# A change to a kernel

A Trainium2 kernel in raw Bass. Each change is traced through the code before it is run; then its result is given, and at the end why.

## The inputs

From the reference program:

~~~python
D_MODEL = 1024
BATCH = 1
SEQ = 256
DEPTH = 2
GRID_W = 64
CTX_LEN = 256
N_HEADS_A = 4
DH_A = 64
DV_A = 2 * DH_A
WIDTH_A = N_HEADS_A * DV_A
N_HEADS_B = 4
DK_B = 64
DV_B = 64
WIDTH_BK = N_HEADS_B * DK_B
WIDTH_B = N_HEADS_B * DV_B
FN_GROUPS = 4
FN_GROUP_DIM = 64
WIDTH_C = FN_GROUPS * FN_GROUP_DIM
MIX_WIDTH = WIDTH_A + WIDTH_B + WIDTH_C
PROJ_SIZES = (WIDTH_A, WIDTH_A, WIDTH_A, WIDTH_BK, WIDTH_BK, WIDTH_BK, WIDTH_B, WIDTH_B, WIDTH_C)
PROJ_WIDTH = 3 * WIDTH_A + 3 * WIDTH_BK + 2 * WIDTH_B + WIDTH_C
D_FF = 2816
CONV_W = 3
Q_BLOCK = 128
CHUNK = 64
ROPE_BASE = 10000.0
EPS = 1e-6
N_MIXERS = 2
CONV_EXPAND = 2
CONV_WIDTH = D_MODEL * CONV_EXPAND
CONV_K = 3
HEAD_DIM = 64
HEADS_PER_GROUP = D_MODEL // HEAD_DIM
DILATED_GROUPS = ((128, 1), (512, 4), (2048, 16))
N_GROUPS = len(DILATED_GROUPS)
ATTN_WIDTH = HEADS_PER_GROUP * HEAD_DIM
QKV_COLS = N_GROUPS * 3 * ATTN_WIDTH
BLOCK = 128
N_BUCKETS = 32
MAX_DISTANCE = 2048
N_CONV_LAYERS = (DEPTH + 1) // 2
def setup_inputs(seed=0):
    out = dict(first_inputs(seed))
    for name, value in second_inputs(seed + 1).items():
        if name != "x":
            out[name + "_2"] = value
    return out
def setup_inputs(seed=0):
    import zlib
    import numpy as np
    out = dict(_drawn_inputs(seed))
    spreads = {}
    factors = {'lam_qk': 4.407,
     'subln_w': 3.04,
     'hgrn_norm_w': 6.316,
     'conv_b': 4.745,
     'attn_norm_2': 2.802,
     'attn_q_gain_2': 6.793,
     'attn_k_gain_2': 6.529}
    for name, (base, spread) in spreads.items():
        noise = np.random.default_rng([zlib.crc32(name.encode()), seed]).standard_normal(out[name].shape)
        drawn = base * np.exp(spread * noise) if base else spread * noise
        out[name] = __import__('jax').numpy.asarray(drawn.astype(out[name].dtype))
    for name, factor in factors.items():
        out[name] = (out[name] * factor).astype(out[name].dtype)
    return out
~~~

## The kernel

This version passes the check below. Parts that the changes do not touch are left out, as marked.

~~~python
import math
from contextlib import ExitStack
import numpy as np
import concourse.bass as bass
from concourse import mybir
F32 = mybir.dt.float32
F32R = mybir.dt.float32r
U8 = mybir.dt.uint8
ALU = mybir.AluOpType
ACT = mybir.ActivationFunctionType
AX = mybir.AxisListType
P = 128
DM = 1024
KT = DM // P
SEQ = 256
NT = 4
# ... lines 17 to 23 left out
NG = 3
NH = 16
LEVELS = 8
BANKS = 8
SLOTS = 3
# ... lines 29 to 34 left out
def scan_matrices():
    u, tau = np.arange(P)[:, None], np.arange(P)[None, :]
    out = np.zeros((P, 2, 9, P), np.float32)
    for level in range(1, LEVELS):
# ... lines 39 to 45 left out
def level_masks():
    s, t = np.arange(P)[:, None], np.arange(P)[None, :]
    out = np.zeros((P, 2, LEVELS, P), np.float32)
    out[:, 0, 0] = out[:, 1, 0] = s == t
    for level in range(1, LEVELS):
# ... lines 51 to 75 left out
def constants():
# ... lines 77 to 79 left out
    scale = 1.0 / math.sqrt(SEQ * 64)
    both = np.concatenate([np.cos(ang), np.sin(ang)], axis=1) * scale
    dft_seq = both.reshape(2, P, 512).transpose(1, 0, 2).reshape(P, -1).astype(np.float32)
# ... lines 83 to 91 left out
    wide = np.concatenate([ident, ident[::-1], sel.reshape(P, -1), means, dft_seq, dft_cos, dft_sin, rotate_matrix(), cos, sin,
# ... lines 93 to 102 left out
    return np.ascontiguousarray(wide), level_masks(), hot, tab
class Signal:
    def __init__(self, sem, keys):
        self.sem = sem
        self.count = {k: i + 1 for i, k in enumerate(keys)}
    def after(self, key):
        return self.count[key]
# ... lines 110 to 112 left out
    def one(self):
        self.n += 1
        return 1
def program(nc, A, wide_c, mask_c, hot_c, tab_c, out):
    ctx = ExitStack()
    def sb(name, cols, dt=F32, rows=P):
        return ctx.enter_context(nc.sbuf_tensor(name, [rows, cols], dt))
    def sem(name):
        return ctx.enter_context(nc.semaphore(name))
    with ctx:
        def at_top(name, cols, dt, above):
            return nc.alloc_sbuf_tensor_at(name, [P, cols], dt, offset=top + 4 * above)
        top = (nc.sbuf_top - 4 * (SLOTS * SLOT + 2 * KT * 512)) // 32 * 32
        ring = at_top("weights", SLOTS * SLOT, F32, 0)
        ring_lo = at_top("weights_low", SLOTS * SLOT, F32R, 0)
        ht_hi = at_top("normed_t_high", KT * 512, F32R, SLOTS * SLOT)
        ht_lo = at_top("normed_t_low", KT * 512, F32R, SLOTS * SLOT + KT * 512)
        ht_r = at_top("mixer_scratch", KT * 512, F32, SLOTS * SLOT)
        ht_b = at_top("mixer_scratch_2", KT * 512, F32, SLOTS * SLOT + KT * 512)
        ring_hi = sb("weights_high", HIGH * SLOT, F32R)
        res = sb("residual", NT * DM)
        arena = sb("arena", 12288)
        mg = sb("merge_and_gates", 6144)
        scr = sb("scratch", 3840)
        wide = sb("wide_consts", 128 * 4 + 128 + 1024 + 256 + 128 + 512 + 2304)
        masks = sb("level_masks_sb", 2 * LEVELS * P, U8)
# ... lines 139 to 142 left out
        ps = ctx.enter_context(nc.psum_tensor("acc", [P, BANKS, 512], F32))
        RES = res[:, :].rearrange("p (t n) -> p t n", t=NT)
# ... lines 145 to 147 left out
        XS = mg[:, 0:4096].rearrange("p (t n) -> p t n", t=NT)
# ... lines 149 to 155 left out
        VA = arena[:, 0:2048].rearrange("p (t n) -> p t n", t=NT)
        GL = arena[:, 2048:4096].rearrange("p (t n) -> p t n", t=NT)
        IH = arena[:, 4096:5120].rearrange("p (t n) -> p t n", t=NT)
        GH = arena[:, 5120:6144].rearrange("p (t n) -> p t n", t=NT)
        UF = arena[:, 6144:7168].rearrange("p (t n) -> p t n", t=NT)
        QA = arena[:, 7168:9216].rearrange("p (h n) -> p h n", h=NH_A)
        KA = arena[:, 9216:11264].rearrange("p (h n) -> p h n", h=NH_A)
        QH = arena[:, 11264:12288].rearrange("p (k n) -> p k n", k=2)
        HF = arena[:, 0:FT * 512].rearrange("p (f n) -> p f n", f=FT)
        YC = arena[:, 0:ET * SEQ].rearrange("p (f n) -> p f n", f=ET)
        QK2 = arena[:, :].rearrange("p (g a h n) -> p g a h n", g=NG, a=2, h=8)
        at = [0]
# ... lines 168 to 173 stand in the diff
        means = part(wide, 128)
        dft_seq = part(wide, 1024).rearrange("p (k n) -> p k n", k=2)
        dft_cos, dft_sin, rot = part(wide, 128), part(wide, 128), part(wide, 128)
        cosT, sinT = part(wide, 256), part(wide, 256)
        m0 = at[0]
        SM = part(wide, 2304).rearrange("p (d l n) -> p d l n", d=2, l=9)
        BIAS = wide[:, m0:m0 + 2304].rearrange("p (b g n) -> p b g n", b=3, g=NG)
        MASK = masks[:, :].rearrange("p (d l n) -> p d l n", d=2, l=LEVELS)
        pos = [0]
        def sm(n):
            return part(small, n, pos)
        ssq, rstd, EPS_COL = sm(4), sm(4), sm(1)
        modt = sm(128).rearrange("p (l m k s) -> p l m k s", l=2, m=4, k=KT)
        csil = sm(16).rearrange("p (s k) -> p s k", s=2)
# ... lines 188 to 204 left out
        KTT = scr[:, 2048:2560].rearrange("p (b q n) -> p b q n", b=2, q=2)
        ACC = scr[:, 2560:3584].rearrange("p (d a h n) -> p d a h n", d=2, a=2, h=2)
        ST = scr[:, 3584:3840].rearrange("p (d q n) -> p d q n", d=2, q=2)
# ... lines 208 to 214 left out
        AT = arena[:, 6144:7168].rearrange("p (b n) -> p b n", b=2)
# ... lines 216 to 218 left out
        cond = cond_t[:, :].rearrange("p (k s) -> p k s", k=KT)
# ... lines 220 to 224 left out
        LG = scr[:, 0:1536].rearrange("p (b g n) -> p b g n", b=2, g=NG)
        E3 = scr[:, 1536:3072].rearrange("p (b n) -> p b n", b=2)
        Y2 = ht_r[:, 0:2048].rearrange("p (t n) -> p t n", t=2)
        YT2 = mg[:, 0:2048].rearrange("p (k n) -> p k n", k=KT)
        hot = res[0:32 + NG, 0:384]
        tabx = res[0:32 + NG, 384:384 + NG * NH]
        vec = res[0:NG * NH, 512:512 + 384]
        vec_d = nc.dram_tensor("bias_rows", [NG * NH, 384], F32, kind="Internal").ap()
        slot_in = [sem(f"slot_in{i}") for i in range(SLOTS)]
        slot_part = sem("slot_read_part_way")
        read_at, parts_read = [], [0]
# ... lines 236 to 241 stand in the diff
        s_wf = sem("fnet_in")
        s_gb = sem("gate_bias_in")
        s_fw = sem("final_weight_in")
        s_vec = sem("bias_rows_out")
        s_hot = sem("hot_in")
        s_bias = [sem(f"bias_in{i}") for i in range(3)]
        s_out = sem("result_out")
        vector_step, scalar_step, pool_step = sem("vector_step"), sem("scalar_step"), sem("pool_step")
        def S(name, keys):
            return Signal(sem(name), keys)
        NORMS = [("n1", 0), ("n2", 0), ("n1", 1), ("n2", 1), ("fn", 0), ("cn", 0), ("an", 0)]
        def norm_tiles(N):
            return range(NT) if N in (("n1", 0), ("n2", 0), ("n1", 1)) else range(2, NT)
        nk = [(N, t) for N in NORMS for t in norm_tiles(N)]
        squared = S("row_squares", nk)
        row_scale = S("row_scale", nk)
        scaled = S("scaled", [k for k in nk if k[0] != ("fn", 0)])
        res_new = S("residual_new", [("w_out", 0), ("w_down", 0), ("w_out", 1), ("w_down", 1), ("final", 0)])
        s_silu, c_ready = sem("silu_of_c"), sem("c_ready")
# ... lines 261 to 320 left out
        col = {"c": column(as_rows(A["c"].rearrange("a n -> (a n)")), 8), "cc": column(as_rows(A["c_ctx"]), 8)}
        for li in range(DEPTH):
            col["b_ada", li] = column(as_rows(A["b_ada"][li, :]), 48)
            col["n1", li] = column(as_rows(A["norm1_w"][li, :]), 8)
            col["n2", li] = column(as_rows(A["norm2_w"][li, :]), 8)
            col["subln", li] = column(A["subln_w"][li:li + 1, :], 1)
            for j in range(3):
                col["cw", li, j] = column(as_rows(A["conv_w"][li, j, :]), 2 * FT)
            col["cb", li] = column(as_rows(A["conv_b"][li, :]), 2 * FT)
        col["cn", 0] = column(as_rows(A["conv_norm_2"][0, :]), 8)
        col["an", 0] = column(as_rows(A["attn_norm_2"][0, :]), 8)
        for j in range(3):
            col["cw2", j] = column(as_rows(A["conv_w_2"][0, j, :]), ET)
        col["gain", 0] = column(A["attn_q_gain_2"][0, :, :], NG, True)
        col["gain", 1] = column(A["attn_k_gain_2"][0, :, :], NG, True)
        NCOL = ncol[0]
        assert NCOL <= 568
        small_ins = [(lam_rows.rearrange("p l a n -> p (l a n)"), A["lam_qk"].rearrange("l a n -> (l a n)").partition_broadcast(P)),
                     (hw.rearrange("p l n -> p (l n)"), A["hgrn_norm_w"].rearrange("l n -> (l n)").partition_broadcast(P))]
        for src, c, r, m, halves in col_loads:
            if halves:
                small_ins += [(rows[r:r + m, c, 0:64], src), (rows[r:r + m, c, 64:128], src)]
            else:
                small_ins.append((rows[r:r + m, c, :], src))
        def pcol(key, j=0):
            return cols[:, col[key] + j:col[key] + j + 1]
        def slot(n, t=None):
            return (ring if t is None else t)[:, (n % SLOTS) * SLOT:(n % SLOTS + 1) * SLOT]
# ... lines 349 to 362 left out
        def owed(N):
            return {"n1": 2 * N[1], "n2": 2, "cn": 2, "an": 2}[N[0]]
# ... lines 365 to 368 left out
        def plan_ada(li, n):
            by_columns(("ada", li, n), A["w_ada"][li, :, :], 256 * n)
# ... lines 371 to 375 left out
        for li in range(DEPTH):
            W = A["w_in"][li, :, :]
# ... lines 378 to 384 left out
            for c in range(2):
                for h in range(2):
                    by_rows(("w_out", li, c, h), A["w_out"][li, :, :], 512 * h, 4, 512 * c)
            for f2 in range(FT // 2):
                for a in range(2):
                    by_columns(("w_up", li, f2, a), A["w_up"][li, :, :], DFF * a + 256 * f2)
                    for lj in fill(("w_up", li), 2 * f2 + a):
                        plan_ada(*lj)
            for c in range(2):
                for r0, nrow in DOWN:
                    by_rows(("w_down", li, c, r0), A["w_down"][li, :, :], P * r0, nrow, 512 * c)
        C_IN = (1, 2, 3, 0)
        for e in range(ET // 2):
            for q in C_IN:
                by_columns(("c_in", e, q), A["conv_w_in_2"][0, :, :], CEXP * q + 256 * e)
        C_OUT = [(4 * i, 4) for i in range(ET // 4)]
        for c in range(2):
            for r0, nrow in C_OUT:
                by_rows(("c_out", c, r0), A["conv_w_out_2"][0, :, :], P * r0, nrow, 512 * c)
        W = A["attn_w_in_2"][0, :, :]
# ... lines 405 to 413 left out
        for c in range(2):
            for h in range(2):
                by_rows(("a_out", c, h), A["attn_w_out_2"][0, :, :], 512 * h, 4, 512 * c)
# ... lines 417 to 421 left out
        for li in range(DEPTH):
# ... lines 423 to 435 left out
        def full_after(key):
            return finished[key]
# ... lines 438 to 468 left out
        block = ctx.enter_context(nc.Block())
        @block.tensor
        def _(pe):
# ... lines 472 to 496 left out
            def release(part_way=None):
                if part_way is None:
# ... lines 499 to 503 left out
            def norm(N):
                first = True
                for k in range(KT):
                    o = open_group((N, k))
                    for t in norm_tiles(N):
                        if first:
                            pe.wait_ge(scaled.sem, scaled.after((N, t)))
                        last = pe.transpose(o[:, cols_of(t)], XS[:, t, k * P:(k + 1) * P], ident)
                    first = False
                    last.then_inc(full, 1)
            def wait_normed(N):
                pe.wait_ge(ht_done.sem, ht_done.after((N, KT - 1)))
            def ada(li, n):
                wh, wl = halves(weights(("ada", li, n)), KT)
                o = open_group(("ada", li, n))
                for k in range(KT):
                    pe.matmul(o[0:4, 0:256], cond[:, k, :], wh[:, k, :], start=(k == 0), stop=False)
                    last = pe.matmul(o[0:4, 0:256], cond[:, k, :], wl[:, k, :], start=False, stop=(k == KT - 1))
                last.then_inc(full, 1)
                release()
            def ada_spread(li, n):
# ... lines 525 to 530 left out
                else:
                    o = open_group(("mc", li, n))
# ... lines 533 to 543 left out
            def tok_out(key_of, name, tiles, n_of, c_of=cols_of):
                outs = {}
                for h in range(2):
                    wh, wl = halves(weights((*name, h)), 4)
                    for t in tiles:
# ... lines 549 to 558 left out
            def w_in(li):
                live = range(NT) if li == 0 else range(2, NT)
                xcols = slice(0, 512) if li == 0 else slice(256, 512)
                wait_normed(("n1", li))
                n = 0
                def after():
                    for lj in fill(("w_in", li), n):
                        ada(*lj)
                    for lj in spread(("w_in", li), n):
                        ada_spread(*lj)
                for name, cs in (("qa", xcols), ("ka", slice(0, 512))):
                    for h in range(2):
                        w = weights(("w_in", li, name, h))
                        for m in range(2):
                            t_out((name, li, 2 * h + m), w, m, cs)
# ... lines 574 to 579 stand in the diff
                        o = open_group(("rot", name, li, h))
                        pe.matmul(o[:, 0:256], rot, X[:, h, 256:512], start=True, stop=True).then_inc(full, 1)
                for name in ("va", "ihgh"):
                    for _ in tok_out(lambda t: (name, li, t), ("w_in", li, name), range(NT),
                                     lambda t: 256 if name == "ihgh" and t not in live else 512):
                        after()
                        n += 1
                w = weights(("w_in", li, "qh", 0))
                for p in range(2):
                    t_out(("qh", li, p), w, p, xcols)
                release()
                after()
# ... lines 592 to 798 left out
            def ffn(li):
                xcols = slice(0, 512) if li == 0 else slice(256, 512)
                live = range(NT) if li == 0 else range(2, NT)
                norm(("n2", li))
                wait_normed(("n2", li))
                for f2 in range(FT // 2):
                    for a in range(2):
                        w = weights(("w_up", li, f2, a))
                        for j in range(2):
                            t_out(("u", li, 2 * f2 + j, a), w, j, xcols)
                        release()
                        for lj in fill(("w_up", li), 2 * f2 + a):
                            ada(*lj)
# ... lines 812 to 818 stand in the diff
                o = open_group(("cols", c))
                pe.transpose(o[:, 0:n], rows[0:n, c, :], ident[0:n, 0:n]).then_inc(full, 1)
            pe.wait_ge(c_ready, 1)
            for n in range(9):
                for lj in fill("start", n):
                    ada(*lj)
                for lj in spread("start", n):
                    ada_spread(*lj)
            for li in range(DEPTH):
                norm(("n1", li))
                w_in(li)
                fourier(li)
# ... lines 831 to 834 left out
            norm(("cn", 0))
# ... lines 836 to 846 left out
            norm(("an", 0))
# ... lines 848 to 918 left out
                        last = pe.matmul(o[:, 0:64], E3[:, u % 2, c:c + P], V2[:, g, kt, h * 64:(h + 1) * 64],
                                         start=(j == 0), stop=(j == len(blocks) - 1))
                    last.then_inc(full, 1)
            for u in range(U - 8, U):
                pe.wait_ge(*taken_after(("o2", u)))
            for k in range(KT):
                o = open_group(("yT", k))
                for t in range(2):
                    last = pe.matmul(o[:, t * P:(t + 1) * P], Y2[:, t, k * P:(k + 1) * P], flip, start=True, stop=True)
                last.then_inc(full, 1)
            rows_twice(("a_out",), (2, 3), cols_of)
# ... lines 930 to 942 stand in the diff
                sp.dma_start(slot(n)[:, 0:k * m].rearrange("p (k n) -> p k n", k=k), src).then_inc(slot_in[n % SLOTS], 16)
            for c in range(2):
                for t in range(2):
                    sp.wait_ge(*taken_after(("a_out", c, 2 + t)))
                    sp.dma_start(out[0, t * P:(t + 1) * P, c * 512:(c + 1) * 512],
                                 RES[:, 2 + t, c * 512:(c + 1) * 512]).then_inc(s_out, 16)
            sp.wait_ge(s_out, 64)
        @block.gpsimd
        def _(pool):
            line = Line()
            def root(dst, mean):
                pool.tensor_scalar(dst, mean, EPS, None, ALU.add).then_inc(pool_step, line.one())
                pool.wait_ge(pool_step, line.n)
                return pool.tensor_tensor(dst, dst, minus_half[:, 0:mean.shape[1]], ALU.pow)
            def pow_norm(N):
                for t in norm_tiles(N):
                    pool.wait_ge(squared.sem, squared.after((N, t)))
# ... lines 960 to 979 left out
            def gate_bias(li, g):
                row = A["b_ada"][li, (2 + 3 * g) * DM:(3 + 3 * g) * DM]
# ... lines 982 to 987 left out
            pool.dma_start(wf, A["w_fnet"][0, :, :].rearrange("(f p) n -> p f n", p=P)).then_inc(s_wf, 16)
            for li in range(DEPTH):
                pow_norm(("n1", li))
# ... lines 991 to 995 left out
                if li == 0:
                    gate_bias(1, 0)
                    pool.dma_start(lb_rows, A["lb_param"].rearrange("l d n -> l (d n)").partition_broadcast(P)).then_inc(s_lb, 16)
                    pool.dma_start(wf, A["w_fnet"][1, :, :].rearrange("(f p) n -> p f n", p=P)).then_inc(s_wf, 16)
            pool.dma_start(GB[:, 0, :], A["final_norm_w"].partition_broadcast(P)).then_inc(s_fw, 16)
            pow_norm(("fn", 0))
            pool.dma_start(hot, hot_c).then_inc(s_hot, 16)
            pool.dma_start(tabx[0:32, :], A["rel_bias_2"]).then_inc(s_hot, 16)
            pool.dma_start(tabx[32:32 + NG, :], tab_c).then_inc(s_hot, 16)
            pow_norm(("cn", 0))
            pool.wait_ge(*taken_after("vec"))
            pool.dma_start(vec_d, vec).then_inc(s_vec, 16)
            pool.wait_ge(s_vec, 16)
            pow_norm(("an", 0))
            for h in range(NH):
                if h >= 3:
                    pool.wait_ge(b_max.sem, b_max.after((h - 3, 1)))
                src = bass.AP(tensor=vec_d.tensor, offset=h * 384, ap=[[1, P], [NH * 384, NG], [1, 256]])
                pool.dma_start(BIAS[:, h % 3, :, :], src).then_inc(s_bias[h % 3], 16)
            for b in range(3):
                pool.wait_ge(s_bias[b], 16 * len(range(b, NH, 3)))
# ... lines 1017 to 1022 stand in the diff
                act.activation(dst, bank(key, n), ACT.Copy).then_inc(taken_of(key), 1)
            next_slot = [0]
            def split_next():
                n = next_slot[0]
                if n == len(plan):
                    return
                next_slot[0] += 1
                used = plan[n][1].shape[1] * plan[n][1].shape[2]
                act.wait_ge(slot_in[n % SLOTS], 16 * (n // SLOTS + 1))
# ... lines 1032 to 1039 stand in the diff
                    elif N == ("an", 0):
                        act.wait_ge(*taken_after(("c_out", 1, 3)))
                        act.wait_ge(*taken_after(("c_out", 0, 3)))
# ... lines 1043 to 1052 stand in the diff
                    act.wait_ge(full, full_after((N, k)))
                    if k >= 2:
                        act.wait_ge(ht_done.sem, ht_done.after((N, k - 2)))
                    x, v = bank((N, k)), n_t[:, k % 2, :]
                    if N[0] in ("n1", "n2"):
                        m = 0 if N[0] == "n1" else 2
                        if 0 in norm_tiles(N):
                            act.activation(v[:, 0:256], x[:, 0:256], ACT.Identity, scale=nscale[:, k, 1:2],
                                           bias=modt[:, N[1], m, k, 1:2]).then_inc(scalar_step, line.one())
                        act.activation(v[:, 256:512], x[:, 256:512], ACT.Identity, scale=nscale[:, k, 0:1],
                                       bias=modt[:, N[1], m, k, 0:1]).then_inc(taken_of((N, k)), 1)
                    else:
                        act.activation(v[:, 256:512], x[:, 256:512], ACT.Copy, scale=pcol(N, k)).then_inc(taken_of((N, k)), 1)
                for n in range(owed(N)):
                    split_next()
# ... lines 1068 to 1071 left out
            def w_in(li):
                lo = 0 if li == 0 else 256
                if li:
                    act.wait_ge(lb_abs, 1)
                    act.activation(lb_rows[:, 1, :], lb_rows[:, 0, :], ACT.Abs).then_inc(scalar_step, line.one())
                    act.wait_ge(scalar_step, line.n)
                    act.activation(lb_rows[:, 1, :], lb_rows[:, 1, :], ACT.Exp, scale=-1.0).then_inc(scalar_step, line.one())
                    act.wait_ge(scalar_step, line.n)
                    act.activation(lb_rows[:, 1, :], lb_rows[:, 1, :], ACT.Ln, bias=1.0).then_inc(lb_exp, 1)
                for n, (name, h, _) in enumerate(W_IN):
                    if name in ("qa", "ka"):
                        X, l0 = (QA, lo) if name == "qa" else (KA, 0)
# ... lines 1084 to 1089 stand in the diff
                        for t in range(NT):
                            key = ("ihgh", li, t)
                            act.wait_ge(full, full_after(key))
                            if li == 0 or t >= 2:
                                act.activation(GH[:, t, :], bank(key)[:, 256:512], ACT.Silu).then_inc(scalar_step, line.one())
                            act.activation(IH[:, t, :], bank(key)[:, 0:256], ACT.Copy).then_inc(taken_of(key), 1)
                    elif name == "qh":
                        for p in range(2):
                            evict(("qh", li, p), QH[:, p, lo:512], 512 - lo)
                    elif name == "uf":
                        for t in (range(NT) if li == 0 else range(2, NT)):
                            evict(("uf", li, t), UF[:, t, :], 256)
# ... lines 1102 to 1110 left out
                for t in range(NT):
                    act.activation(SP[:, t, :], SP[:, t, :], ACT.Exp, scale=-1.0).then_inc(scalar_step, line.one())
# ... lines 1113 to 1115 left out
                if li:
# ... lines 1117 to 1120 left out
                    for t in range(NT):
                        act.activation(BG[:, t, :], BG[:, t, :], ACT.Exp, scale=-1.0).then_inc(scalar_step, line.one())
# ... lines 1123 to 1173 left out
            def attention(li):
# ... lines 1175 to 1177 left out
                for st in range(U + 3):
                    if st < U:
# ... lines 1180 to 1187 left out
                        for c in range(2):
                            ins = act.activation(E2[:, u % 2, c, 0:n], bank(("s", li, u, c), n), ACT.Exp, scale=0.125,
# ... lines 1190 to 1198 left out
                    if 0 <= st - 2 < U:
# ... lines 1200 to 1206 left out
                        act.activation(ON[:, u % 2, :], bank(("av", li, u), P), ACT.Square,
                                       scale=1.0 / math.sqrt(128.0), accum_out=ossq[:, b]).then_inc(o_sq.sem, 1)
                    if 0 <= st - 3 < U:
# ... lines 1210 to 1212 left out
                        act.activation(MT[:, h, cols_of(t)], bank(("oT", li, u), P), ACT.Copy,
                                                           scale=pcol(("subln", li))).then_inc(taken_of(("oT", li, u)), 1)
                    yield
            def split_rows(X, key, n, r0, nrow, lo, last_read=None):
                b = 4 * (n % 2)
                if n == 0 and last_read is not None:
# ... lines 1219 to 1222 left out
            def ffn(li):
                norm(("n2", li))
# ... lines 1225 to 1231 left out
                for f2 in range(FT // 2):
                    for a in range(2):
                        for j in range(2):
# ... lines 1235 to 1239 left out
                            act.activation(FC[:, j, a, 0:w], bank(key, w), ACT.Identity, scale=pcol(("cw", li, 1), a * FT + f),
# ... lines 1241 to 1255 left out
                    part_rows(n)
                    split_next()
            for c in range((NCOL + P - 1) // P):
                n = min(P, NCOL - c * P)
                evict(("cols", c), cols[:, c * P:c * P + n], n)
            act.wait_ge(*taken_after(("cols", 0)))
            act.activation(csil.rearrange("p s k -> p (s k)"), cols[:, 0:16], ACT.Silu).then_inc(s_silu, 1)
            act.wait_ge(lam_sum, 2 * DEPTH)
            act.activation(lam2, lam2, ACT.Exp).then_inc(lam_exp, 1)
            for n in range(HIGH):
                split_next()
# ... lines 1267 to 1272 stand in the diff
                fourier(li)
                weave(hgrn(li), attention(li), mixer_steps(li))
                merge_rec(li)
                act.wait_ge(*taken_after(("oT", li, len(att_units(li)) - 1)))
                for n, r0 in enumerate((0, 4)):
                    lo = 0 if li == 0 else 256
                    split_rows(MT[:, :, lo:512], ("w_out", li, 0, r0), n, r0, 4, lo)
                for n in range(2):
                    split_next()
                ffn(li)
            norm(("fn", 0))
            norm(("cn", 0))
# ... lines 1285 to 1304 left out
            norm(("an", 0))
            pend = []
            def scales_of(four):
# ... lines 1308 to 1313 left out
                for key in four:
                    n = QKEYS.index(key)
                    act.wait_ge(*taken_after(("ms", key)))
                    act.activation(RQ[:, n % 4, :], RQ[:, n % 4, :], ACT.Exp, scale=-0.5).then_inc(q_rs.sem, 1)
            for g, a, j in A_IN:
# ... lines 1319 to 1324 left out
                elif a < 2:
# ... lines 1326 to 1330 left out
                    act.activation(SQ[:, n % 2, :], bank(("qk", key)), ACT.Square, scale=0.125).then_inc(q_sq.sem, 1)
# ... lines 1332 to 1367 left out
        def _(dve):
            line = Line()
            next_slot = [0]
            def split_next():
# ... lines 1372 to 1374 left out
                next_slot[0] += 1
                used = plan[n][1].shape[1] * plan[n][1].shape[2]
                dve.wait_ge(hi_in.sem, hi_in.after(split_keys[n]))
                dve.tensor_tensor(slot(n, ring_lo)[:, 0:used], slot(n)[:, 0:used], hi_slot(n)[:, 0:used], ALU.subtract).then_inc(lo_in.sem, 1)
            def norm(N):
                m = {"n1": 0, "n2": 2}.get(N[0])
                if m is not None:
                    dve.tensor_scalar(nscale, modt[:, N[1], m + 1, :, :], 1.0, None, ALU.add).then_inc(vector_step, line.one())
                    dve.wait_ge(vector_step, line.n)
                    w8 = cols[:, col[N]:col[N] + 8].unsqueeze(2).to_broadcast([P, KT, 2])
                    dve.tensor_tensor(nscale, nscale, w8, ALU.mult).then_inc(vector_step, line.one())
                    dve.wait_ge(vector_step, line.n)
                for t in norm_tiles(N):
                    dve.wait_ge(row_scale.sem, row_scale.after((N, t)))
                    if N == ("fn", 0):
                        if t == 2:
                            dve.wait_ge(s_fw, 16)
                        done = vector_step if t == 2 else res_new.sem
                        dve.scalar_tensor_tensor(RES[:, t, :], RES[:, t, :], rstd[:, t:t + 1], GB[:, 0, :],
                                                 ALU.mult, ALU.mult).then_inc(done, line.one() if t == 2 else 1)
                    else:
                        dve.tensor_scalar(XS[:, t, :], RES[:, t, :], rstd[:, t:t + 1], None, ALU.mult).then_inc(scaled.sem, 1)
                if N == ("fn", 0):
                    return
                lo = 0 if 0 in norm_tiles(N) else 256
                for k in range(KT):
                    v = n_t[:, k % 2, lo:512]
                    dve.wait_ge(*taken_after((N, k)))
                    dve.tensor_copy(HH[:, k, lo:512], v).then_inc(vector_step, line.one())
                    dve.wait_ge(vector_step, line.n)
                    dve.tensor_tensor(HL[:, k, lo:512], v, HH[:, k, lo:512], ALU.subtract).then_inc(ht_done.sem, 1)
                for n in range(owed(N)):
                    split_next()
            seen_gb = [0]
            def ada(li, n):
# ... lines 1410 to 1419 left out
                else:
                    m = {0: 0, 1: 1, 3: 2, 4: 3}[sec]
                    key = ("mc", li, n)
# ... lines 1423 to 1427 left out
                    dve.wait_ge(*taken_after(key))
            def w_in(li):
                if li:
                    dve.wait_ge(s_lb, 16)
                    dve.tensor_tensor(lb_rows[:, 0, :], lb_rows[:, 1, :], lb_rows[:, 0, :], ALU.subtract).then_inc(lb_abs, 1)
                    dve.wait_ge(lb_exp, 1)
                    dve.scalar_tensor_tensor(lb_rows[:, 1, :], lb_rows[:, 0, :], 0.0, lb_rows[:, 1, :], ALU.min,
                                             ALU.subtract).then_inc(vector_step, line.one())
                    dve.wait_ge(vector_step, line.n)
                    dve.tensor_tensor(lb_rows[:, 0, :], lb_rows[:, 1, :], lb_rows[:, 0, :], ALU.subtract).then_inc(vector_step, line.one())
                    dve.wait_ge(vector_step, line.n)
# ... lines 1439 to 1444 stand in the diff
                                key = ("rot", name2, li, hd)
                                dve.wait_ge(full, full_after(key))
                                b = hd % 2
                                dve.tensor_tensor(rope_t[:, b, :], bank(key, 256), sinT, ALU.mult).then_inc(vector_step, line.one())
                                dve.tensor_tensor(X[:, hd, 256:512], X[:, hd, 256:512], cosT, ALU.mult).then_inc(vector_step, line.one())
                                dve.wait_ge(vector_step, line.n)
                                dve.tensor_tensor(X[:, hd, 256:512], X[:, hd, 256:512], rope_t[:, b, :], ALU.add).then_inc(taken_of(key), 1)
                    if n < len(W_IN) - 1:
                        for _ in range(2):
                            split_next()
                for lj in spread(("w_in", li), len(W_IN)):
                    ada(*lj)
                dve.wait_ge(full, full_after(("zz", li, NT - 1)))
                for t in range(NT):
# ... lines 1459 to 1462 left out
                    dve.scalar_tensor_tensor(GL[:, t, :], z, 0.0, SP[:, t, :], ALU.min,
                                             ALU.subtract).then_inc(done, line.one() if li else 1)
                    if li:
# ... lines 1466 to 1468 left out
                        dve.tensor_tensor(BG[:, t, :], GL[:, t, :], lb_rows[:, 1, :], ALU.subtract).then_inc(b_gap.sem, 1)
                    else:
                        dve.wait_ge(g_ready.sem, g_ready.after((li, t)))
                    dve.tensor_tensor(KTOK[:, t, :], GL[:, t, :], z, ALU.subtract).then_inc(taken_of(key), 1)
# ... lines 1473 to 1481 left out
            def hgrn(li):
                un = units(li)
                def gates(i):
                    d, t = un[i]
                    b = i % 2
                    if is_full(li, i):
# ... lines 1488 to 1498 left out
                        for level in range(1, LEVELS):
                            B = level_block(level)
                            for hf in range(2):
                                src = q if hf == 1 - d else KTT[:, b, :, :]
                                for p in range(2):
                                    x = XE[b][:, p, level - 1, :].rearrange("p (m h n) -> p m h n", h=2, n=B)[:, :, hf, :]
                                    y = src[:, p, :].rearrange("p (m h n) -> p m h n", h=2, n=B)[:, :, hf, :]
# ... lines 1506 to 1512 left out
                def apply(i):
# ... lines 1514 to 1533 left out
                    if is_full(li, i):
                        for par in range(2):
# ... lines 1536 to 1538 left out
                            src = bank(key, P).rearrange("p (q n) -> p q n", q=2)
                            if (d, t) in ((0, 0), (1, 1), (0, 2), (1, 3)):
                                dve.tensor_copy(o, src).then_inc(taken_of(key), 1)
                            else:
                                dve.tensor_tensor(o, src, o, ALU.add).then_inc(taken_of(key), 1)
                    if i < 6:
                        key = ("SU", li, i)
                        dve.wait_ge(full, full_after(key))
                        for p in range(2):
                            for hh in range(2):
                                r = slice(64 * hh, 64 * hh + 64)
                                dst = ST[r, d, p, :]
                                new = bank(key)[r, p * P + hh * 64:p * P + hh * 64 + 64]
                                if i < 2:
                                    ins = dve.tensor_copy(dst, new)
                                else:
                                    ins = dve.scalar_tensor_tensor(dst, dst, SE[r, b, 256 + p:257 + p], new, ALU.mult, ALU.add)
# ... lines 1556 to 1560 left out
                dve.wait_ge(s_mask, 1)
# ... lines 1562 to 1633 left out
            def add_out(name, live, c, gated, signal=None):
                for i, t in enumerate(live):
                    key = (*name, c, t)
                    dve.wait_ge(full, full_after(key))
                    r = RES[:, t, c * 512:(c + 1) * 512]
# ... lines 1639 to 1646 left out
                    if signal is not None and t == NT - 1:
# ... lines 1648 to 1650 left out
            def split_rows(X, key, n, r0, nrow, lo):
# ... lines 1652 to 1654 left out
                dve.tensor_tensor(HL[:, b:b + nrow, c], X[:, r0:r0 + nrow, :], HH[:, b:b + nrow, c], ALU.subtract).then_inc(part_lo.sem, 1)
            def ffn(li):
                norm(("n2", li))
# ... lines 1658 to 1686 left out
                    if 2 * f2 + 2 == FT:
                        for n in range(2):
                            part_rows(n)
                    for j in range(2):
                        f = 2 * f2 + j
                        dve.wait_ge(f_exp.sem, f_exp.after((li, f)))
                        dve.tensor_tensor(HF[:, f, lo:512], FC[:, j, 2, 0:w], FC[:, j, 1, 0:w], ALU.mult).then_inc(f_out.sem, 1)
                split_next()
                for n in range(2, 2 * len(DOWN)):
                    part_rows(n)
                    split_next()
# ... lines 1698 to 1705 stand in the diff
                for a in range(2):
                    dve.tensor_tensor_reduce(out=lam_tmp, in0=lam_rows[:, li, 2 * a, :], in1=lam_rows[:, li, 2 * a + 1, :],
# ... lines 1708 to 1713 stand in the diff
            for li in range(DEPTH):
                dve.tensor_tensor(neglam[:, li:li + 1], lam2[:, li, 1:2], lam2[:, li, 0:1], ALU.subtract).then_inc(vector_step, line.one())
                dve.wait_ge(vector_step, line.n)
# ... lines 1717 to 1727 stand in the diff
                for lj in spread("start", n):
                    ada(*lj)
            for li in range(DEPTH):
                norm(("n1", li))
                w_in(li)
                weave(hgrn(li), attention(li), mixer_steps(li), combine(li))
                live = range(NT) if li == 0 else range(2, NT)
                lo = 0 if li == 0 else 256
                for n, r0 in enumerate((0, 4)):
                    split_rows(MT[:, :, lo:512], ("w_out", li, 0, r0), n, r0, 4, lo)
                for n in range(2):
# ... lines 1739 to 1742 left out
            norm(("fn", 0))
            norm(("cn", 0))
# ... lines 1745 to 1777 left out
            norm(("an", 0))
# ... lines 1779 to 1783 left out
            def scale(four):
# ... lines 1785 to 1788 left out
            for g, a, j in A_IN:
                if g != "z" and a < 2:
# ... lines 1791 to 1796 left out
                    if len(pend) == 5:
                        scale(pend[:4])
                        pend = pend[4:]
                elif a == 2 and j == 0:
                    scale(pend)
# ... lines 1802 to 1804 left out
            for st in range(len(BU) + 2):
                if st < len(BU):
# ... lines 1807 to 1814 left out
                    for part_, gs in enumerate(((0, 1), (2,))):
# ... lines 1816 to 1818 left out
                        src = bank(key).rearrange("p (g n) -> p g n", g=2)[:, 0:ng, 0:n]
                        dve.scalar_tensor_tensor(LG[:, b, g0:g0 + ng, 0:n], src, 0.125,
# ... lines 1821 to 1856 left out
_INS = ["x", "c", "ctx", "c_ctx", "w_ada", "b_ada", "norm1_w", "norm2_w", "w_in", "lam_qk", "subln_w", "lb_param",
# ... lines 1858 to 1860 left out
def kernel(**inputs):
# ... lines 1862 to 1872 left out
    for name, a in zip(("wide", "masks", "hot", "tab"), constants()):
# ... lines 1874 to 1879 left out
~~~

## The check

Each version is built for the chip and then run in the instruction-level simulator with its race detector on. The run must end, and the outputs must be finite and agree with the reference within bounds. A version can fail by a data race, a semaphore race, a deadlock, NaN or inf, wrong values, a read of memory that it has not written, or a refusal by the build. The simulator fills memory that was never written with NaN and refuses most reads of bytes that still belong to an earlier tile.

## Change 1, to the kernel above

~~~diff
--- before.py
+++ after.py
@@ -168,6 +168,7 @@
         def part(t, n, pos=at):
             pos[0] += n
             return t[:, pos[0] - n:pos[0]]
+        FIRST = 4 * 128
         ident = part(wide, 128)
         flip = part(wide, 128)
         sel = part(wide, 256).rearrange("p (s n) -> p s n", s=2)
@@ -236,6 +237,7 @@
         full = sem("psum_full")
         taken = [sem(f"psum_taken{i}") for i in range(BANKS)]
         s_in, s_const = sem("residual_in"), sem("constants_in")
+        s_first = sem("first_constants_in")
         s_small, s_eps, s_mask = sem("small_in"), sem("eps_ready"), sem("masks_ready")
         s_half = sem("minus_half_ready")
         s_lb = sem("bounds_in")
@@ -574,6 +576,8 @@
                         release()
                         after()
                         n += 1
+                if li == 0:
+                    pe.wait_ge(s_const, 32)
                 for name, X in (("qa", QA), ("ka", KA)):
                     for h in range(NH_A):
                         pe.wait_ge(*taken_after((name, li, h)))
@@ -812,7 +816,7 @@
                         for lj in spread(("w_up", li), 2 * f2 + a):
                             ada_spread(*lj)
                 rows_out(("w_down", li), DOWN, live, cols_of, FT)
-            pe.wait_ge(s_const, 32)
+            pe.wait_ge(s_first, 16)
             pe.wait_ge(s_small, 16 * len(small_ins))
             for c in range((NCOL + P - 1) // P):
                 n = min(P, NCOL - c * P)
@@ -930,13 +934,16 @@
             assert read[0] == len(plan)
         @block.sync
         def _(sp):
-            sp.dma_start(wide[:, :], wide_c).then_inc(s_const, 16)
-            sp.dma_start(arena[:, 0:2 * LEVELS * P], mask_c).then_inc(s_const, 16)
-            for dst, src in small_ins:
+            sp.dma_start(wide[:, 0:FIRST], wide_c[:, 0:FIRST]).then_inc(s_first, 16)
+            for dst, src in small_ins[0::2]:
                 sp.dma_start(dst, src).then_inc(s_small, 16)
-            sp.dma_start(RES[:, 0:2, :], A["ctx"].rearrange("a (t p) n -> p (a t) n", p=P)).then_inc(s_in, 16)
-            sp.dma_start(RES[:, 2:4, :], A["x"].rearrange("a (t p) n -> p (a t) n", p=P)).then_inc(s_in, 16)
             for n, (key, src) in enumerate(plan):
+                if n == SLOTS:
+                    sp.dma_start(RES[:, 0:2, :], A["ctx"].rearrange("a (t p) n -> p (a t) n", p=P)).then_inc(s_in, 16)
+                    sp.dma_start(RES[:, 2:4, :], A["x"].rearrange("a (t p) n -> p (a t) n", p=P)).then_inc(s_in, 16)
+                if n == 8:
+                    sp.dma_start(wide[:, FIRST:], wide_c[:, FIRST:]).then_inc(s_const, 16)
+                    sp.dma_start(arena[:, 0:2 * LEVELS * P], mask_c).then_inc(s_const, 16)
                 if n >= SLOTS:
                     sp.wait_ge(*read_at[n - SLOTS])
                 _, k, m = src.shape
@@ -1017,6 +1024,8 @@
         @block.scalar
         def _(act):
             line = Line()
+            for dst, src in small_ins[1::2]:
+                act.dma_start(dst, src).then_inc(s_small, 16)
             act.wait_ge(s_eps, 1)
             def evict(key, dst, n):
                 act.wait_ge(full, full_after(key))
@@ -1032,8 +1041,8 @@
                 if n >= HIGH:
                     act.wait_ge(*read_at[n - HIGH])
                 act.activation(hi_slot(n)[:, 0:used], slot(n)[:, 0:used], ACT.Copy).then_inc(hi_in.sem, 1)
-            def norm(N):
-                for t in norm_tiles(N):
+            def squares(N, tiles=None):
+                for t in norm_tiles(N) if tiles is None else tiles:
                     if N == ("n1", 0):
                         if t == 0:
                             act.wait_ge(s_in, 32)
@@ -1043,10 +1052,13 @@
                     elif t == norm_tiles(N)[0]:
                         act.wait_ge(res_new.sem, res_new.after({("n2", 0): ("w_out", 0), ("n1", 1): ("w_down", 0), ("n2", 1): ("w_out", 1),
                                            ("fn", 0): ("w_down", 1), ("cn", 0): ("final", 0)}[N]))
-                    if N == ("n1", 0) and t == NT - 1:
-                        act.wait_ge(full, full_after(("mc", 0, 7)))
-                    act.activation(XS[:, t, :], RES[:, t, :], ACT.Square, scale=1.0 / 32.0,
+                    if t == NT - 1:
+                        act.wait_ge(squared.sem, squared.after((N, t - 1)))
+                    act.activation(XS[:, min(t, 2), :], RES[:, t, :], ACT.Square, scale=1.0 / 32.0,
                                    accum_out=ssq[:, t:t + 1]).then_inc(squared.sem, 1)
+            def norm(N):
+                if N != ("n1", 0):
+                    squares(N)
                 if N == ("fn", 0):
                     return
                 for k in range(KT):
@@ -1084,6 +1096,8 @@
                         for m in range(2):
                             evict((name, li, 2 * h + m), X[:, 2 * h + m, l0:512], 512 - l0)
                     elif name == "va" and h:
+                        if li == 0:
+                            act.wait_ge(s_mask, 1)
                         for t in range(NT):
                             evict(("va", li, t), VA[:, t, :], 512)
                     elif name == "ihgh" and h:
@@ -1267,6 +1281,8 @@
             for n in range(8):
                 ada(0, n)
                 split_next()
+                if n >= 4:
+                    squares(("n1", 0), [n - 4])
             for li in range(DEPTH):
                 norm(("n1", li))
                 w_in(li)
@@ -1439,6 +1455,9 @@
                 for n, (name, h, _) in enumerate(W_IN):
                     for lj in spread(("w_in", li), n):
                         ada(*lj)
+                    if n == 3 and li == 0:
+                        dve.wait_ge(s_const, 32)
+                        dve.tensor_copy(masks[:, :], arena[:, 0:2 * LEVELS * P]).then_inc(s_mask, 1)
                     if n == 3:
                         for name2, X in (("qa", QA), ("ka", KA)):
                             for hd in range(NH_A):
@@ -1698,8 +1717,6 @@
                     if n == len(DOWN) + 2:
                         add_out(("w_down", li), live, 0, True)
                 add_out(("w_down", li), live, 1, True, res_new)
-            dve.wait_ge(s_const, 32)
-            dve.tensor_copy(masks[:, :], arena[:, 0:2 * LEVELS * P]).then_inc(s_mask, 1)
             dve.memset(EPS_COL, EPS).then_inc(s_eps, 1)
             dve.wait_ge(s_small, 16 * len(small_ins))
             for li in range(DEPTH):
@@ -1708,6 +1725,11 @@
                                              scale=1.0, scalar=0.0, op0=ALU.mult, op1=ALU.add,
                                              accum_out=lam2[:, li, a:a + 1]).then_inc(lam_sum, 1)
                     dve.wait_ge(lam_sum, 2 * li + a + 1)
+            both = csil.rearrange("p s k -> p k s")
+            dve.wait_ge(s_silu, 1)
+            dve.tensor_copy(cond[:, :, 0:2], both).then_inc(vector_step, line.one())
+            dve.wait_ge(vector_step, line.n)
+            dve.tensor_tensor(cond[:, :, 2:4], both, cond[:, :, 0:2], ALU.subtract).then_inc(c_ready, 1)
             for n in range(HIGH):
                 split_next()
             dve.wait_ge(lam_exp, 1)
@@ -1717,11 +1739,6 @@
                 dve.tensor_scalar(neglam[:, li:li + 1], neglam[:, li:li + 1], -(0.8 - 0.6 * math.exp(-0.3 * li)), None, ALU.add).then_inc(vector_step, line.one())
             for c in range((NCOL + P - 1) // P):
                 dve.wait_ge(*taken_after(("cols", c)))
-            both = csil.rearrange("p s k -> p k s")
-            dve.wait_ge(s_silu, 1)
-            dve.tensor_copy(cond[:, :, 0:2], both).then_inc(vector_step, line.one())
-            dve.wait_ge(vector_step, line.n)
-            dve.tensor_tensor(cond[:, :, 2:4], both, cond[:, :, 0:2], ALU.subtract).then_inc(c_ready, 1)
             for n in range(9):
                 for lj in fill("start", n):
                     split_next()
~~~

### Trace

1. Hunks in order.
 - `FIRST = 4 * 128` = 512: column split of `wide`.
 - New semaphore `s_first`.
 - PE `w_in`: for `li == 0`, waits `s_const` 32 before the `rot` matmuls.
 - PE start: waits `s_first` 16 in place of `s_const` 32.
 - SP: loads `wide[:, 0:512]`, then the even `small_ins`. `RES` loads move to plan trip 3; the rest of `wide` and the masks into `arena[:, 0:2048]` move to trip 8.
 - ACT: issues the odd `small_ins`.
 - ACT: `norm` is split into `squares(N, tiles)`. The wait on `full_after(("mc", 0, 7))` is gone, the junk output becomes `XS[:, min(t, 2), :]`, and a wait on `squared` is added at t = 3. `norm` skips squares for `("n1", 0)`.
 - ACT `w_in`: waits `s_mask` before evicting VA.
 - ACT start: `squares(("n1", 0), [n - 4])` after `ada(0, n)`, for n = 4..7.
 - DVE `w_in`: `s_const` wait and mask copy at n == 3, removed from the start.
 - DVE: the `cond` build moves ahead of the `HIGH` splits.

2. Constants. `part(wide, ...)` gives ident 0:128, flip 128:256, sel 256:512, means from 512. PE's opening transposes read `ident`, covered by `s_first` 16. Does anything read past 512 before `s_const`? The first printed PE use is `rot`, behind the new wait; DVE's first is `sinT`/`cosT`, behind its wait at n == 3. Later PE constants follow the `rot` point in PE's program order, which comes after its own wait. Closed for the printed readers.

3. `s_small`. Two queues now increment it by 16 per DMA, and the waiters need `16 * len(small_ins)`. The slices 0::2 and 1::2 partition the list, so the total is reached only when every DMA has added its full 16. The Trainium skill's page on DMA warns that intermediate values say nothing about which bytes have landed; the only printed waits take the full total. DMAs issued from ACT are legal. Closed.

4. SP order. At trip 3 the `RES` loads are issued before `sp.wait_ge(*read_at[0])`, so ACT's wait for `s_in` 32 at t = 0 does not wait on ACT's own later work. At trip 8 the two constant loads are issued before the wait on `read_at[5]`, after that on `read_at[4]`. The plan entries the start loop consumes are `ada(0, n)`, read by PE before any `w_in` wait on `s_const`. No cycle: `s_const` needs slot reads 0..4, which need none of the waits on `s_const`. Closed.

5. Masks. `arena[:, 0:2048]` is VA. QA is 7168:9216 and KA is 9216:11264, so their evictions miss the staging. VA evictions wait `s_mask` 1, raised by the DVE copy out of the staging. DVE reaches trip n = 3 by way of q/k slots 0..3, without needing VA's eviction. The later `dve.wait_ge(s_mask, 1)` is still satisfied. Closed.

6. `cond`. DVE waits `s_silu` 1 earlier. ACT raises that after evicting cols, which needs PE's transposes, `s_first`, `s_small` and `s_eps`. `EPS_COL` is still set and `lam_sum` still incremented before this DVE wait. ACT's `HIGH` splits come after its wait on `lam_sum`, which DVE has already met. `vector_step` still receives its increments in DVE program order with matching `line.n`. Closed.

7. The dropped wait on `mc 0 7`. It kept t = 3's junk off `XS[:, 3, :]` until PE had finished. The junk now goes to `XS[:, 2, :]`, so ACT's t = 3 Square does not touch `XS[:, 3, :]`. DVE's scaled write of `XS[:, 3, :]` comes after `ada(*lj)` over `spread("start", n)`, and `modt` for that norm is made there. The full body of that `ada` is left out. Nothing printed shows a fault here.

8. `XS[:, 2, :]`. Its writers in one norm, taking N = `("n2", 1)`, tiles 2 and 3:
 - ACT t = 2: Square into `XS[:, min(2, 2), :]`, then `squared` + 1.
 - ACT t = 3: waits `squared.after((N, 2))`, then Square into `XS[:, min(3, 2), :]`, which is `XS[:, 2, :]` again.
 - DVE t = 2: waits `row_scale.after((N, 2))`, then `dve.tensor_scalar(XS[:, t, :], RES[:, t, :], rstd...)` into `XS[:, 2, :]`, then `scaled` + 1.
 The added wait orders ACT's two writes with each other. Does anything order ACT's second write with DVE's?

9. Follow DVE's wait. `row_scale` has one key per (N, t). Pool raises it from `pow_norm`, whose loop waits per tile: `pool.wait_ge(squared.sem, squared.after((N, t)))`. For t = 2 that is the count ACT's t = 2 Square produced. The rest of the loop body is left out, but the printed wait sits inside the per-tile loop, and the value asked for t = 2 does not include t = 3. So once `squared` reaches (N, 2), both sides are released: ACT starts t = 3's Square into `XS[:, 2, :]`, while Pool's pow leads to DVE's scaled write of the same 1024 columns. ACT's t = 3 Square waits on nothing from DVE, and DVE's t = 2 write waits on nothing that follows ACT's t = 3.

10. Would the earlier placement for `("n1", 0)` save that norm? ACT runs `ada(0, 7)`, `split_next()`, then `squares(..., [3])`. DVE goes through its start loop and then `norm(("n1", 0))`. Its t = 2 wait needs only `squared` count 3, made after `ada(0, 6)`. What DVE takes from `ada(0, 7)` precedes ACT's t = 3 Square in ACT's order, so it does not cover that Square either. The same unordered pair exists in the first norm, and again in each later one except `("fn", 0)`, where DVE writes `RES` rather than `XS`.

11. Consequence by timing. The skill's ScalarE page puts a 1024-element ACTIVATE near 1 µs, while Pool's two steps and DVE's start fall in that same stretch for later norms. If the Square lands last, PE transposes squares of tile 3 in place of tile 2's normed rows. In the old code t = 3's junk went to `XS[:, 3, :]`, which DVE wrote only after `row_scale.after((N, 3))`, itself after that Square. The `min(t, 2)` breaks that link.

12. Weighing. The loads, constants, masks and `cond` close on their waits. The remaining fault is a write by ACT and a write by DVE to `XS[:, 2, :]` with no semaphore path between them. It is present in the first norm on every schedule as a missing order, and precedes any comparison of values. Wrong values would be a second symptom only. The one doubt is the hidden tail of `pow_norm`, were it to hold back row 2 until row 3. The forecast is a data race.

Verdict before the run: it fails with a data race (chance of passing: 9 in 100).

### Result

The version failed with a data race.

~~~text
RaceCondition: Single-core race (core 0)
WRITE(merge_and_gates) without proper synchronization with prior op WRITE(merge_and_gates) which is Activation instruction #46, but this WRITE is only synchronized with Activation instructions through #45.
Prior Instruction I-12833 : ACT Activation wait:S[row_squares]>=3 out=[dt.float32@merge_and_gates_set+2048:[[6144, 128], [1, 1024]], dt.float32@small_set+3:[[364, 128], [1, 1]]] in=[dt.float32@residual_set+3072:[[4096, 128], [1, 1024]], 0, 0.03125, 0] func=ActivationFunctionType.Square  update:S[row_squares]++1
Current Instruction I-15431 : DVE TensorScalarPtr wait:S[row_scale]>=3 out=[dt.float32@merge_and_gates_set+2048:[[6144, 128], [1, 1024]]] in=[dt.float32@residual_set+2048:[[4096, 128], [1, 1024]], dt.float32@small_set+6:[[364, 128], [1, 1]]] op0=AluOpType.mult reverse0=False op1=AluOpType.bypass reverse1=False apply_transpose=False is_tensor_scalar_addr=False is_scalar_tensor_tensor=False is_tensor_tensor_scan=False negate_second_output=False  update:S[scaled]++1
~~~

## Trying a fix

Steps 8 to 10 found this fault: Activation #46, waiting `row_squares` >= 3, is tile 3's Square into `XS[:, 2, :]`; DVE's tile-2 write waits only `row_scale` >= 3. The repair must hold that write until tile 3's Square has finished.

~~~diff
--- before.py
+++ after.py
@@ -1402,5 +1402,5 @@
                     dve.wait_ge(vector_step, line.n)
                 for t in norm_tiles(N):
-                    dve.wait_ge(row_scale.sem, row_scale.after((N, t)))
+                    dve.wait_ge(row_scale.sem, row_scale.after((N, NT - 1 if t == 2 else t)))
                     if N == ("fn", 0):
                         if t == 2:
~~~

Every norm ends with tile 3, so the later count makes DVE's tile-2 write follow tile 3's Square through `squared`, Pool and `row_scale`. ACT's Squares and, in the printed lines, Pool's waits need nothing from DVE's tile-2 write, so no cycle appears. The early Squares and the dropped wait stay. The main risk is a second fault hidden behind the first: staging in left-out lines that shares bytes with `XS` or with the moved loads. Chance of passing: 80 in 100.

The patched version passed the check.

The run confirms that the later `row_scale` count cures the fault under the check; the patched version was not run on a chip. It orders more than needed: in `("fn", 0)` DVE writes `RES`, and elsewhere tile 2's scaling also waits for Pool's tile 3 result. The chain from tile 3's Square to `row_scale` of tile 3 passes through the left-out tail of `pow_norm`, so before the run that link was assumed; the pass bears it out. "The repair must hold that write" is too strong: Squares into `XS[:, t, :]`, as before the change, with the `("mc", 0, 7)` wait restored for the first norm, would also remove the pair.

## Why change 1 failed

The rule is from the Trainium skill's overview: engines run independently, and unsynchronised access to the same memory is a real hazard. Before the change tile 3's Square wrote `XS[:, 3, :]`, and DVE wrote that slot only after `row_scale` of tile 3, which follows the Square. The added `squared` wait orders only ACT's own two Squares. A chip could therefore transpose squares instead of normed rows; this was not run.

The trace in hindsight. The forecast was right. Steps 8 and 9 decided it, and step 10 carried it to the first norm. Step 7's purpose for the removed `("mc", 0, 7)` wait rested on left-out lines and was a guess; the patched version passes without that wait. Step 12's doubt about the hidden tail of `pow_norm` is settled: the message shows no such order. Step 10's claim that the pair recurs in later norms follows from the code, but the message names only the first; the patched version orders the pair in every norm. Steps 2 to 6 fit the later pass, in which the lines they trace are unchanged, trip 8 included, though that pass is a simulator result and tests none of them alone.

To carry over. When a change redirects a throwaway output into a buffer slot that another engine also uses, check that a wait, direct or through other engines, orders the redirected write itself with that use, and not only the slot's former writer.
